# A change to a kernel

A Trainium2 kernel in Tile. Each change is traced through the code before it is run; then its result is given, and at the end why.

## The inputs

From the reference program:

~~~python
D_MODEL = 1024
BATCH = 1
SEQ = 512
DEPTH = 1
D_MIX = D_MODEL
D_RET = D_MIX // 2
D_POOL = D_MIX - D_RET
RET_HEADS = 8
RET_HEAD_DIM = D_RET // RET_HEADS
RET_CHUNK = 128
ROPE_BASE = 10000.0
POOL_WINDOWS = (2, 4, 8, 16)
POOL_GROUPS = len(POOL_WINDOWS)
POOL_GROUP_DIM = D_POOL // POOL_GROUPS
D_IN_PROJ = 4 * D_RET + D_POOL
N_EXPERTS = 32
TOP_K = 4
D_EXPERT = D_MODEL
SWIGLU_LIMIT = 7.0
SWIGLU_ALPHA = 1.702
PLE_DIM = 256
NORM_EPS = 1e-5
GN_EPS = 1e-5
CHUNK = 64
ROPE_THETA = 10000.0
RMS_EPS = 1e-6
NEG_INF = -1e30
A_HEADS = 8
A_HEAD_DIM = 64
A_WIDTH = A_HEADS * A_HEAD_DIM
IDX_HEADS = 8
IDX_DIM = 64
IDX_ROPE_DIM = 32
TOPK_MAX = 256
SPARSE_Q_BLOCK = 32
B_HEADS = 8
B_NOPE_DIM = 64
B_ROPE_DIM = 32
B_QK_DIM = B_NOPE_DIM + B_ROPE_DIM
B_V_DIM = 64
B_WIDTH = B_HEADS * B_V_DIM
Q_LORA = 384
KV_LORA = 256
DENSE_Q_BLOCK = 128
D_MIX_2 = A_WIDTH + B_WIDTH
_drawn_inputs = setup_inputs
def setup_inputs(seed=0):
    out = dict(first_inputs(seed))
    for name, value in second_inputs(seed + 1).items():
        if name != "x":
            out[name + "_2"] = value
    return out
def setup_inputs(seed=0):
    import zlib
    import numpy as np
    out = dict(_drawn_inputs(seed))
    spreads = {}
    factors = {'expert_b_gate_up': 5.548,
     'expert_b_down': 6.203,
     'norm_ple_w': 8.0,
     'norm_gain_2': 6.672,
     'a_q_norm_2': 8.0,
     'a_k_norm_2': 8.0,
     'b_q_latent_norm_2': 8.0,
     'b_kv_latent_norm_2': 8.0,
     'b_q_norm_2': 8.0,
     'b_k_norm_2': 8.0}
    for name, (base, spread) in spreads.items():
        noise = np.random.default_rng([zlib.crc32(name.encode()), seed]).standard_normal(out[name].shape)
        drawn = base * np.exp(spread * noise) if base else spread * noise
        out[name] = __import__('jax').numpy.asarray(drawn.astype(out[name].dtype))
    for name, factor in factors.items():
        out[name] = (out[name] * factor).astype(out[name].dtype)
    return out
~~~

## The kernel

This version passes the check below. Parts that the changes do not touch are left out, as marked.

~~~python
import math
from contextlib import ExitStack
import numpy as np
import concourse.bass as bass
import concourse.tile as tile
from concourse import mybir
F32 = mybir.dt.float32
F32R = mybir.dt.float32r
BF16 = mybir.dt.bfloat16
I32 = mybir.dt.int32
U32 = mybir.dt.uint32
AF = mybir.ActivationFunctionType
ALU = mybir.AluOpType
AX = mybir.AxisListType
S = 512
D = 1024
NE = 32
TOPK = 4
CAP = 96
FEW = 64
LESS = [i >= 2 and (i % 2 == 0 or i == 31) for i in range(NE)]
NT = 4
FAR = 4096.0
# ... lines 24 to 30 stand in the diff
DENSE = 2.0
DENSE_ON = 0.7
CHOSEN = 1.5
WARM = 10
GUESS, STEP = 2667363328, 1.58454729
ORDER = ((0, 2, 4, 6, 1, 3, 5, 7), (0, 2, 1, 3, 4, 6, 5, 7), (0, 1, 2, 3, 4, 5, 6, 7))
def const_tables():
# ... lines 38 to 43 left out
    t["iota"] = np.broadcast_to(p.astype(f32), (128, 128))
# ... lines 45 to 47 left out
    t["tok"] = np.stack([t1 // 16, t1 % 16], axis=1).astype(f32)
    t["sel"] = (p[:, None] % 32 == np.arange(32)[None, :]).astype(f32)
# ... lines 50 to 54 left out
    ranks[[i for i in range(NE) if not LESS[i]] + [i for i in range(NE) if LESS[i]]] = np.arange(NE)
    t["ranks"] = np.broadcast_to(np.concatenate([ranks, ranks + NE]), (128, 2 * NE))
    t["second"] = (NE * (p[:, None] // NE)).astype(f32)
    t["caps"] = np.broadcast_to(np.where(LESS, FEW, CAP).astype(f32), (128, NE))
# ... lines 59 to 75 left out
    for k, a in t.items():
        i = 1 if k in late else 0
        a = np.asarray(a, f32).reshape(128, -1)
        parts[i].append(a)
# ... lines 80 to 96 left out
    tabs = []
    for d in (64, 32):
# ... lines 99 to 101 left out
        for f in (np.cos, np.sin):
            tabs.append(f(ang).astype(f32).reshape(NT, 128, half).transpose(1, 0, 2).reshape(128, -1))
# ... lines 104 to 107 left out
        self.part = part
    def tile(self, *a, **kw):
        return self.part
# ... lines 111 to 113 left out
    def tile(self, *a, **kw):
        self.pools.append(self.pools.pop(0))
        return self.pools[-1].tile(*a, **kw)
class Kern:
# ... lines 118 to 125 left out
    def next(self, ring):
        ring.append(ring.pop(0))
        return ring[-1]
# ... lines 129 to 135 left out
    def split(self, raw, k, n, dst=None, parts=1, after=None):
# ... lines 137 to 140 left out
        hi, lo = dst
# ... lines 142 to 148 left out
    def mm3(self, out, a, b, first, last):
        mm = self.nc.tensor.matmul
        mm(out, a[0], b[0], start=first, stop=False)
        mm(out, a[1], b[0], start=False, stop=False)
        mm(out, a[0], b[1], start=False, stop=last)
# ... lines 154 to 182 left out
        ps = (pool or self.tr).tile([128, n, m], F32, tag="tr", name="tr")
# ... lines 184 to 190 left out
    def split_in(self, ps, dst, sl, which="hl"):
        dh, dl = dst
        if "h" in which:
            self.nc.scalar.activation(dh[:, :, sl], ps, AF.Copy)
        if "l" in which:
            self.nc.vector.tensor_tensor(out=dl[:, :, sl], in0=ps, in1=dh[:, :, sl].bitcast(F32), op=ALU.subtract)
# ... lines 197 to 202 left out
    def tok(self, t):
        return slice(t * 128, t * 128 + 128)
    def wsrc(self, w, k0, nk, n0, n):
        return w[k0 * 128:(k0 + nk) * 128, n0:n0 + n].rearrange("(k p) n -> p k n", p=128)
    def linear(self, w, n0, n, acts, epilogue, kt=8, by_tile=False, raw=None, then=None):
# ... lines 208 to 215 left out
        for pair in ((0, 1), (2, 3)):
            ps = {t: self.mm.tile([128, 512], F32, tag="mm", name="mm") for t in pair}
            for c0 in range(0, kt, ck):
                if c0 not in res:
                    res[c0] = self.split(raw[c0], ck, n, parts=2) if raw else self.wchunk(self.wsrc(w, c0, ck, n0, n), ck, n)
                hi, lo = res[c0]
# ... lines 222 to 252 left out
    def by_tile(self, res, acts, sl, order=(0, 1)):
        ah, al = acts
        out = []
        for half in res:
            ps = self.mm.tile([128, 512], F32, tag="mm", name="mm")
            for c in order:
                hi, lo = half[c]
# ... lines 260 to 268 left out
    def run(self):
        tc, nc, I = self.tc, self.nc, self.I
        with ExitStack() as g:
            self.con = g.enter_context(tc.tile_pool(name="con", bufs=1))
            self.dr = g.enter_context(tc.tile_pool(name="dr", bufs=1, space=bass.MemoryType.DRAM))
            self.h = self.con.tile([128, NT, D], F32, name="h")
            self.hn_d = self.dr.tile([S, D], F32, name="hn_d")
# ... lines 276 to 279 left out
            with ExitStack() as a:
# ... lines 281 to 287 left out
                with ExitStack() as f:
                    Q = f.enter_context(tc.tile_pool(name="mq", bufs=2, reuse_waits="tile"))
# ... lines 290 to 295 left out
    def psum(self, f, name, mm, tr, **more):
        PS = bass.MemoryType.PSUM
        self.mm = f.enter_context(self.tc.tile_pool(name="mm" + name, bufs=mm, space=PS))
        self.tr = f.enter_context(self.tc.tile_pool(name="tr" + name, bufs=tr, space=PS))
# ... lines 300 to 339 left out
    def front(self, f):
        tc, nc, I = self.tc, self.nc, self.I
        self.psum(f, "f", 4, 4)
        P = f.enter_context(tc.tile_pool(name="fs", bufs=1))
        B8 = f.enter_context(tc.tile_pool(name="f8", bufs=4))
        A = f.enter_context(tc.tile_pool(name="fp", bufs=1))
        T2 = f.enter_context(tc.tile_pool(name="f2", bufs=2))
# ... lines 347 to 350 left out
        ps = self.tr.tile([128, 512], F32, tag="tr", name="tr")
# ... lines 352 to 357 left out
        first, last = slice(0, 512), slice(512, D)
# ... lines 359 to 398 left out
        def rope(dst, is_k):
            def ep(t, ps):
# ... lines 401 to 405 left out
                tp = self.transpose4(flat)
# ... lines 407 to 419 left out
        ys = []
# ... lines 421 to 423 left out
                ps = self.tr.tile([128, 4, 128], F32, tag="tr", name="tr")
# ... lines 425 to 438 left out
                pss = [self.tr.tile([128, 4, 128], F32, tag="tr", name="tr") for _ in range(2)]
# ... lines 440 to 446 left out
                yps = self.tr.tile([128, 8, 64], F32, tag="tr", name="tr")
# ... lines 448 to 474 left out
        def pool_mix():
# ... lines 476 to 479 left out
                ps = self.tr.tile([128, 4, 128], F32, tag="tr", name="tr")
# ... lines 481 to 492 left out
            for gi in range(4):
                ps = self.tr.tile([128, 512], F32, tag="tr", name="tr")
                nc.tensor.matmul(ps, wp[:, gi, :], pooled[:, gi, :], start=True, stop=True)
                yield
                nc.scalar.activation(ch[:, gi, :], ps, AF.Copy, scale=psc[:, gi:gi + 1])
                nc.vector.scalar_tensor_tensor(out=cl[:, gi, :], in0=ps, scalar=psc[:, gi:gi + 1], in1=ch[:, gi, :].bitcast(F32),
                                               op0=ALU.mult, op1=ALU.subtract)
        def silu(t, ps):
            gg = T2.tile([128, 512], F32, tag="v2", name="gg")
            nc.scalar.activation(gg, ps, AF.Silu, scale=rn[:, t:t + 1])
            nc.vector.tensor_tensor(out=ys[t], in0=ys[t], in1=gg, op=ALU.mult)
            self.split_in(self.transpose4(ys[t]), cd[1], self.tok(t))
# ... lines 505 to 507 left out
        nc.scalar.activation(T2.tile([128, 512], F32, tag="v2", name="early")[:, 0:1], ys[3][:, 0:1], AF.Silu)
# ... lines 509 to 518 left out
        s2 = [[R.tile([128, 1], F32, tag=f"rs{t}{j}", name="rs", bufs=1) for j in range(2)] for t in range(NT)]
        def turned(t, half):
            o = slice(512 * half, 512 * half + 512)
            yield
            ps = self.transpose4(self.h[:, t, :], 4 * half)
            nc.scalar.activation(hT[t][:, 4 * half:4 * half + 4, :], ps, AF.Copy)
            self.sumsq(self.h[:, t, o], s2[t][half])
            yield
            if half:
                nc.scalar.dma_start(self.y_d[self.tok(t), :], self.h[:, t, :])
                yield from self.router(t, hT[t], s2[t], hg[t], R)
        hg = {}
        def gained(t, half):
            o = slice(512 * half, 512 * half + 512)
            hg[t] = hg.get(t, []) + [T2.tile([128, 512], F32, tag="rt1", name="hg")]
            nc.gpsimd.tensor_tensor(out=hg[t][half], in0=self.h[:, t, o], in1=self.rgain[:, o], op=ALU.mult)
        for t in range(NT):
            for half in range(2):
                o = slice(512 * half, 512 * half + 512)
                xt = T2.tile([128, 512], F32, tag="v2", name="xt")
                nc.gpsimd.dma_start(xt, I["x"][0, self.tok(t), o])
                ps, = self.by_tile(res[half:half + 1], cat, self.tok(t))
                nc.vector.tensor_tensor(out=self.h[:, t, o], in0=ps, in1=xt, op=ALU.add)
                gained(t, half)
                self.fill(turned(t, half), 2.0)
        self.drain()
    def router_setup(self, T4):
        nc, I, c, C = self.nc, self.I, self.c, self.rp
        self.rgain = self.bcast_row(T4, I["norm_moe_w"], D, "g_moe", tag="t4")
# ... lines 548 to 554 left out
        for k in ("before", "ones", "iota"):
            self.bf[k] = C.tile([128, 128], BF16, name="b_" + k)
            nc.vector.tensor_copy(self.bf[k], c[k])
        self.by_e = C.tile([128, NT, 2, NE], F32, name="by_e")
        self.G, self.posm = self.by_e[:, :, 1], self.by_e[:, :, 0]
        self.tcols0 = C.tile([128, NT, 2, 5], BF16, name="tcols0")
        self.tokens(self.tcols0, 2)
        self.mask = C.tile([128, NT, NE], BF16, name="mask")
    def router(self, t, hT, s2, hg, T):
        nc, c = self.nc, self.c
        rb, rw, bf, mask, G = self.rb, self.rw, self.bf, self.mask, self.G
        ss = T.tile([128, 1], F32, tag="rss", name="rss")
# ... lines 567 to 574 stand in the diff
        yield
        lg = T.tile([128, NE], F32, tag="lg", name="lg")
        nc.vector.scalar_tensor_tensor(out=lg, in0=lp[:, 0:NE], scalar=rs, in1=rb, op0=ALU.mult, op1=ALU.add)
        tv = T.tile([128, 8], F32, tag="tv", name="tv")
        ti = T.tile([128, 8], U32, tag="ti", name="ti")
        nc.vector.max(out=tv, in_=lg)
        nc.vector.max_index(out=ti, in_max=tv, in_values=lg)
# ... lines 582 to 587 left out
        nc.scalar.activation(ge, tv[:, 0:4], AF.Exp, bias=nm, accum_out=gs)
# ... lines 589 to 591 left out
        nc.vector.tensor_tensor(out=eq, in0=c["iota"][:, 0:NE, None].to_broadcast([128, NE, 4]),
                                in1=tf[:, None, :].to_broadcast([128, NE, 4]), op=ALU.is_equal)
        mk = T.tile([128, NE], F32, tag="mk", name="mk")
        nc.vector.tensor_reduce(out=mk, in_=eq, op=ALU.add, axis=AX.X)
# ... lines 596 to 598 left out
        nc.vector.tensor_reduce(out=G[:, t, :], in_=eg, op=ALU.add, axis=AX.X)
        yield
        pp = self.tr.tile([128, 512], F32, tag="tr", name="tr")
        for a in range(t + 1):
            nc.tensor.matmul(pp[:, 0:NE], bf["before" if a == t else "ones"], mask[:, a, :], start=(a == 0), stop=(a == t))
# ... lines 604 to 606 left out
    def tokens(self, cols, n):
        tok = self.c["tok"].rearrange("p (a t) -> p a t", a=2)
        for t in range(NT):
            self.nc.gpsimd.tensor_copy(cols[:, t, :, 0:2], tok[:, :, t][:, None, :].to_broadcast([128, n, 2]))
    def gates(self, G, cols, n, T):
        nc = self.nc
        res = T.tile([128, NT, n], F32, tag=f"res{n}", name="res", bufs=1)
        nc.vector.tensor_copy(cols[:, :, :, 2], G)
        nc.vector.tensor_tensor(out=res, in0=G, in1=cols[:, :, :, 2], op=ALU.subtract)
        nc.vector.tensor_copy(cols[:, :, :, 3], res)
        nc.vector.tensor_tensor(out=res, in0=res, in1=cols[:, :, :, 3], op=ALU.subtract)
        nc.vector.tensor_copy(cols[:, :, :, 4], res)
    def slots(self, i0, n, T, late=None):
        for t3 in self.slots_by(i0, n, T, self.tr.tile([128, 512], F32, tag="tr", name="tr"), late):
            pass
        return t3
    def slots_by(self, i0, n, T, ps, late=None):
        nc, c = self.nc, self.c
        pre = "m" if late is None else "o"
        by, cols = (self.by_e, self.tcols0) if i0 == 0 and late is None else (self.by_i, self.tcols)
        for j in range(n):
            i = i0 + j
            for t in range(NT):
                at = by[:, t, 0, i:i + 1]
                oh = T.tile([128, 128], BF16, tag="oh", name="oh", bufs=10)
                if late is None:
                    k = 2 if LESS[i] else 1
                    row = self.bf["iota"][:, None, 0:128 // k].to_broadcast([128, k, 128 // k])
                    nc.vector.tensor_scalar(oh.rearrange("p (k m) -> p k m", k=k), row, at, None, op0=ALU.is_equal)
                else:
                    nc.vector.tensor_scalar(oh, c["iota"], float((FEW if LESS[i] else CAP) + CAP * late), at, op0=ALU.add, op1=ALU.is_equal)
# ... lines 638 to 643 left out
        gi = T.tile([128, n], I32, tag=pre + "gi", name="gi", bufs=5)
        gt = T.tile([128, n], F32, tag=pre + "gt", name="gt", bufs=5)
        nc.vector.scalar_tensor_tensor(out=v, in0=tb[:, :, 0], scalar=16.0, in1=tb[:, :, 1], op0=ALU.mult, op1=ALU.add)
        nc.vector.tensor_scalar(z, v, 0.0, c["far"], op0=ALU.is_equal, op1=ALU.mult)
        nc.vector.scalar_tensor_tensor(out=v, in0=v, scalar=-1.0, in1=z, op0=ALU.add, op1=ALU.add)
        nc.vector.tensor_copy(gi, v)
# ... lines 650 to 664 stand in the diff
        nc.vector.tensor_reduce(out=rank[:, 1:2], in_=own, op=ALU.add, axis=AX.X)
# ... lines 666 to 681 stand in the diff
        nc.vector.tensor_scalar(cf[:, 0:NE], cf[:, 0:NE], 0.0, None, op0=ALU.max)
# ... lines 683 to 697 stand in the diff
        self.psum(f, "m", 3, 1)
        two = [self.tr, f.enter_context(tc.tile_pool(name="trn", bufs=1, space=bass.MemoryType.PSUM))]
        self.tr = Turns(list(two))
        P = f.enter_context(tc.tile_pool(name="mp", bufs=1))
        T = f.enter_context(tc.tile_pool(name="mt", bufs=2))
        sel = P.tile([128, 2, NE], F32R, name="sel")
        nc.gpsimd.memset(sel.bitcast(F32), 0.0)
        self.by_i = P.tile([128, NT, 2, NE], F32, name="by_i")
        self.tcols = P.tile([128, NT, NE, 5], BF16, name="tcols")
        self.tokens(self.tcols, NE)
        bt = P.tile([128, D], F32R, name="bt")
        ys = P.tile([128, 2, D], F32, name="ys")
# ... lines 710 to 716 stand in the diff
        X = {}
        halves = [[self.wh[0].tile([128, 2, 1024], F32R, tag=tag, name=tag) for tag in ("wh", "wl")] for _ in range(2)]
        parts = [[a[:, i] for a in pair] for i in range(2) for pair in halves]
        parts += [[P.tile([128, 1024], F32R, name=f"w{k}{i}") for k in "hl"] for i in range(2)]
        self.at_tile, self.jobs = 0, []
        def job(gen, wait=0):
            j = [self.at_tile + wait, gen]
            self.jobs.append(j)
            return j
        def step_job(j):
            try:
                j[0] += next(j[1])
            except StopIteration:
                self.jobs.remove(j)
        def next_tile():
            self.at_tile += 1
            while due := [j for j in self.jobs if j[0] <= self.at_tile]:
                step_job(due[0])
        def finish(j):
            while any(j is k for k in self.jobs):
                step_job(j)
                if not two and (other := [k for k in self.jobs if k is not j]):
                    step_job(other[0])
        def bank():
            while not two:
                yield 1
            pool = two.pop(0)
            ps = pool.tile([128, 512], F32, tag="tr", name="tr")
            return ps, lambda: two.append(pool)
        def now(gen):
            for _ in gen:
                pass
        def tables(e, t3):
            for j in range(BATCHES[e]):
                tabs[e + j] = [a[:, j:j + 1] for a in t3]
        def table(e):
            ps, free = yield from bank()
            gen = self.slots_by(e, BATCHES[e], Q, ps)
            for _ in range(BATCHES[e]):
                next(gen)
                yield 1
            yield LAG
            tables(e, next(gen))
            free()
        def gather(e):
            m = FEW if LESS[e] else CAP
            nc.gpsimd.indirect_dma_start(out=xgs[LESS[e]][0:m], out_offset=None, in_=self.hn_d[:, :],
                                         in_offset=bass.IndirectOffsetOnAxis(ap=tabs[e][0][0:m], axis=0),
                                         bounds_check=S - 1, oob_is_err=False)
        def pair(m, tag):
            t = T.tile([128, 8, 2 * m], F32R, tag=f"{tag}{m}", name=tag)
            return t[:, :, 0:m], t[:, :, m:2 * m], t
        def turned(x, m, p):
            for j in range(2):
                ps, free = yield from bank()
                ps = ps[:, 0:4 * m].rearrange("p (n m) -> p n m", n=4)
                for i in range(4):
                    nc.tensor.transpose(ps[:, i, :], x[0:m, (4 * j + i) * 128:(4 * j + i + 1) * 128], c["ident"][0:m, 0:m])
                yield LAG
                for which in "hl":
                    self.split_in(ps, [a[:, 4 * j:4 * j + 4] for a in p[0:2]], slice(0, m), which)
                    yield 1
                free()
        def fetch(e, wait):
            while e not in tabs:
                yield 1
            gather(e)
            yield wait
            m = FEW if LESS[e] else CAP
            X[e] = pair(m, "x")
# ... lines 787 to 802 stand in the diff
                        for part in (hi, lo):
                            for n in range(2):
                                nc.tensor.matmul(ps[:, n, :], pair[2][:, k, :], part[:, n * 512:n * 512 + 512],
                                                 start=k == 0 and part is hi, stop=k == 7 and part is lo)
# ... lines 807 to 816 stand in the diff
                for n in range(2):
                    raw = T.tile([128, 1024], F32, tag="gs", name="raw")[:, 0:512]
                    both = T.tile([128, 2, 512], F32R, tag="gs", name="both")
                    hi, lo = both[:, 0], both[:, 1]
                    nc.sync.dma_start(raw, src(k * 128, 128, n * 512, 512))
                    nc.scalar.activation(hi, raw, AF.Copy)
                    nc.vector.tensor_tensor(out=lo, in0=raw, in1=hi.bitcast(F32), op=ALU.subtract)
                    self.mm3(ps[:, n, :], (pair[0][:, k, :], pair[1][:, k, :]), (hi, lo), first and k == 0, last and k == 7)
# ... lines 825 to 831 left out
        def clamped(ps, half, p):
            gu = ps.rearrange("p a (m s) -> p (a m) s", s=2)
            gt, up = (T.tile([CAP, 512], F32, tag=tag, name=tag) for tag in ("ag", "au"))
# ... lines 835 to 840 left out
            tp, free = yield from bank()
            tp = tp[:, 0:4 * CAP].rearrange("p (n m) -> p n m", n=4)
            for i in range(4):
                nc.tensor.transpose(tp[:, i, :], up[:, i * 128:(i + 1) * 128], c["ident"][0:CAP, 0:CAP])
            yield LAG
            for which in "hl":
                self.split_in(tp, [a[:, 4 * half:4 * half + 4] for a in p[0:2]], slice(0, CAP), which)
                yield 1
            free()
        def folded(ps, half, p):
            gs = T.tile([128, 2, 512], F32, tag="gs", name="gs")
            nc.scalar.activation(gs, ps, AF.Copy)
            yield 1
            v = gs.rearrange("p a (m s) -> p (a m) s", s=2)
            tp, free = yield from bank()
            tp = tp.rearrange("p (n m) -> p n m", n=8)
            for s in range(2):
                for b in range(4):
                    nc.tensor.matmul(tp[:, 4 * s + b, :], v[:, b * 128:b * 128 + 128, s], c["fold"], start=True, stop=True)
            yield LAG
            gt, up = (T.tile([128, 4, FEW], F32, tag=tag, name=tag) for tag in ("ag", "au"))
            clamp, gelu, mul = glu(gt, up)
            clamp(tp[:, 0:4], tp[:, 4:8])
            free()
# ... lines 865 to 869 left out
            for which in "hl":
                self.split_in(up, [a[:, 4 * half:4 * half + 4] for a in p[0:2]], slice(0, FEW), which)
                yield 1
        def scatter(ps, gate, rows, n=1):
            self.n += 1
            m = ps.shape[0]
            y = ys[0:m, self.n % 2, :]
            nc.scalar.activation(y, ps.rearrange("p a n -> p (a n)"), AF.Copy, scale=gate[0:m])
# ... lines 878 to 881 left out
        at = {}
        def expert(e):
            if e < 2:
                return bass.ds(e, 1)
            if e not in at:
                at[e] = nc.values_load(self.order[0:1, e:e + 1], engines=[mybir.EngineType.SP], min_val=0, max_val=NE - 1)
            return bass.ds(at[e], 1)
        J = {}
        def gate_up(e, half):
            few = LESS[e]
            finish(J[e, "x"])
            ps = self.mm.tile([128 if few else CAP, 2, 512], F32, tag="mm", name="mm")
            def bias(n, first):
                r = FEW if few else CAP
                nc.tensor.matmul(ps[0:r, n, :], sel[:, half, e:e + 1].to_broadcast([128, r]),
                                 bt[:, n * 512:n * 512 + 512], start=first, stop=False)
            ex = expert(e)
            yield from chunks(lambda r, n: wgu[ex, r:r + n, half * 1024:half * 1024 + 1024], ps, X[e], () if few else raws, bias, few)
            if half == 0:
                A[e] = pair(FEW if few else CAP, "a")
            J[e, half] = job((folded if few else clamped)(ps, half, A[e]), LAG)
        def down(e):
            few = LESS[e]
            finish(J[e, 0])
            ps = self.mm.tile([128 if few else CAP, 2, 512], F32, tag="mm", name="mm")
            ex = expert(e)
            for k in chunks(lambda r, n: wdn[ex, r:r + n, :], ps, A[e], few=few):
                yield
                if k == 3:
                    finish(J[e, 1])
            def out():
                scatter(ps, tabs[e][1], tabs[e][0], 2 if few else 1)
                yield 0
            job(out(), LAG)
        def overflow():
            rounds = -(-(S - FEW) // CAP)
            gi_d = self.dr.tile([rounds, CAP, NE], I32, name="gi_d")
            gt_d = self.dr.tile([rounds, CAP, NE], F32, name="gt_d")
            most = nc.values_load(self.beyond[0:1, NE:NE + 1], min_val=0, max_val=S)
            with tc.If(most > 0):
                for r in range(rounds):
                    for e0 in range(0, NE, 8):
                        gi, gt = self.slots(e0, 8, Q, r)
                        for d, a in ((gi_d, gi), (gt_d, gt)):
                            nc.sync.dma_start(d[r, :, e0:e0 + 8], a[0:CAP])
                with tc.For_i(0, NE, 1) as i:
                    here = nc.values_load(self.beyond[0:1, bass.ds(i, 1)], min_val=0, max_val=S)
                    es = bass.ds(nc.values_load(self.order[0:1, bass.ds(i, 1)], min_val=0, max_val=NE - 1), 1)
                    for r in range(rounds):
                        with tc.If(here > CAP * r):
                            gi = T.tile([CAP, 1], I32, tag="rgi", name="ogi")
                            gt = T.tile([CAP, 1], F32, tag="rgt", name="ogt")
                            for d, a in ((gi_d, gi), (gt_d, gt)):
                                nc.sync.dma_start(a, d[r, :, bass.ds(i, 1)])
                            x = T.tile([128, 1024], F32, tag="gs", name="ox")[0:CAP]
                            nc.gpsimd.memset(x, 0.0)
                            nc.gpsimd.indirect_dma_start(out=x, out_offset=None, in_=self.hn_d[:, :],
                                                         in_offset=bass.IndirectOffsetOnAxis(ap=gi[:, 0:1], axis=0),
                                                         bounds_check=S - 1, oob_is_err=False)
                            xp = pair(CAP, "x")
                            now(turned(x, CAP, xp))
                            ap = pair(CAP, "a")
                            for half in range(2):
                                ps = self.mm.tile([CAP, 2, 512], F32, tag="mm", name="mm")
                                cols = slice(half * 1024, half * 1024 + 1024)
                                pieces(lambda a, n, b, m: wgu[es, a:a + n, half * 1024 + b:half * 1024 + b + m].rearrange("o a n -> (o a) n"),
                                       ps, xp, True, True)
                                b = ys[0:CAP, 0, :]
                                row = I["expert_b_gate_up"][0, es, cols]
                                nc.sync.dma_start(b, row.to_broadcast([CAP, 1024]))
                                nc.vector.tensor_tensor(out=b, in0=ps.rearrange("p a n -> p (a n)"), in1=b, op=ALU.add)
                                now(clamped(b.rearrange("p (a n) -> p a n", a=2), half, ap))
                            ps = self.mm.tile([CAP, 2, 512], F32, tag="mm", name="mm")
# ... lines 955 to 961 stand in the diff
                nc.sync.dma_start(y[r:r + NE], I["expert_b_down"][0])
            rows = P.tile([128, NT], I32, name="rows")
            for t in range(NT):
                nc.vector.tensor_scalar(rows[:, t:t + 1], c["far"], 128.0 * t - FAR - 1, None, op0=ALU.add)
            tp, free = yield from bank()
            for t in range(NT):
                g4 = T.tile([128, 4, NE], F32, tag="g4", name="g4")
                nc.vector.tensor_copy(g4, self.G[:, t, None, :].to_broadcast([128, 4, NE]))
                yield 1
                nc.tensor.transpose(tp[:, self.tok(t)], g4.rearrange("p a e -> p (a e)"), c["ident"])
            yield LAG
            nc.scalar.activation(gT, tp, AF.Copy)
            nc.scalar.activation(bs, y, AF.Copy)
            yield 1
            for r in (32, 96):
                q = slice(r, r + NE)
                nc.vector.tensor_tensor(out=gT[q], in0=tp[q], in1=gT[q].bitcast(F32), op=ALU.subtract)
            free()
            yield 1
            nc.vector.tensor_tensor(out=bs[64:128], in0=y[64:128], in1=bs[64:128].bitcast(F32), op=ALU.subtract)
            yield 1
            for t in range(NT):
                for n in range(2):
                    ps, free = yield from bank()
                    nc.tensor.matmul(ps, gT[:, self.tok(t)], bs[:, n * 512:n * 512 + 512], start=True, stop=True)
                    yield 3
                    nc.scalar.activation(y[:, n * 512:n * 512 + 512], ps, AF.Copy)
                    free()
                nc.gpsimd.indirect_dma_start(out=self.y_d[:, :], out_offset=bass.IndirectOffsetOnAxis(ap=rows[:, t:t + 1], axis=0),
# ... lines 991 to 1011 stand in the diff
                if after is not None:
# ... lines 1013 to 1031 stand in the diff
            if self.at_tile >= ALONE and next(few, 0) != 0:
                next_tile()
        for _ in few:
# ... lines 1035 to 1040 stand in the diff
        self.psum(f, "b", 3, 1)
        self.st = f.enter_context(tc.tile_pool(name="stb", bufs=3, space=PS))
        self.po = f.enter_context(tc.tile_pool(name="po", bufs=1, space=PS))
        X = f.enter_context(tc.tile_pool(name="bx", bufs=1, reuse_waits="tile"))
        pt = X.tile([128, NT, 256], F32, tag="xh0", name="pt")
        nc.sync.dma_start(pt, I["p"][0, 0].rearrange("(t p) n -> p t n", p=128))
        wp = X.tile([128, 2, 1024], F32, tag="xl0", name="wp")
        nc.sync.dma_start(wp, self.wsrc(I["ple_proj_w"][0], 0, 2, 0, 1024))
        php = X.tile([128, 2, 2, S], F32R, tag="xl1", name="php")
        wph = X.tile([128, 2, 1024], F32R, tag="xh1", name="wph")
        xd, acts = self.halves(X, "x2")
        s2 = X.tile([128, NT], F32, name="s2")
        with ExitStack() as g:
            self.embed(g, xd, acts, pt, wp, wph, php, s2)
        self.attention(f, X, acts, s2)
    def embed(self, f, xd, acts, pt, wp, wph, php, s2):
# ... lines 1057 to 1059 left out
        T2 = f.enter_context(tc.tile_pool(name="e2", bufs=2, reuse_waits="tile"))
        self.junk = B8.tile([128, D], BF16, name="junk2")
        def inverse(x, eps, tag):
            ss = T2.tile([128, 1], F32, tag=tag, name=tag)
            self.sumsq(x, ss)
            return self.rsqrt(ss, 1, T2, eps, 1.0 / D)
        def projected(pp):
            ph, pl = php[:, 0], php[:, 1]
            flat = pt.rearrange("p t n -> p (t n)")
            for j in range(2):
                ps = self.transpose4(flat, 4 * j, pool=self.st)
                for a in range(2):
                    sl = slice(256 * j, 256 * j + 256)
                    q = ps.rearrange("p (t k) m -> p k t m", k=2)[:, a]
                    o = ph[:, a, sl].rearrange("p (t m) -> p t m", t=2)
                    nc.scalar.activation(o, q, AF.Copy)
                    nc.vector.tensor_tensor(out=pl[:, a, sl].rearrange("p (t m) -> p t m", t=2), in0=q, in1=o.bitcast(F32), op=ALU.subtract)
            lo = [T2.tile([128, D], F32R, tag="xn", name="wpl") for _ in range(2)]
            nc.scalar.activation(wph, wp, AF.Copy)
            for k in range(2):
                nc.vector.tensor_tensor(out=lo[k], in0=wp[:, k, :], in1=wph[:, k, :].bitcast(F32), op=ALU.subtract)
            for t in range(NT):
                sl = self.tok(t)
                for n in range(2):
                    nn = slice(512 * n, 512 * n + 512)
                    ps = self.mm.tile([128, 512], F32, tag="mm", name="mm")
                    for k in range(2):
                        self.mm3(ps, (ph[:, k, sl], pl[:, k, sl]), (wph[:, k, nn], lo[k][:, nn]), k == 0, k == 1)
                    self.evac(pp[:, t, nn], ps)
        def routed(t):
            nc.sync.dma_start(h[:, t, :], self.y_d[self.tok(t), :])
        def gather(t):
            ht = h[:, t, :]
            y = T4.tile([128, D], F32, tag="t4", name="y")
            nc.vector.tensor_tensor(out=y, in0=ht, in1=gp, op=ALU.mult)
            self.turn_in(y, xd, t, pool=self.st)
            rs[t] = inverse(ht, 1e-5, "ss")
        def gated(t, halves=(0, 1)):
            ht = h[:, t, :]
            for half in halves:
                o = slice(512 * half, 512 * half + 512)
                ps, = self.by_tile(res[half:half + 1], acts, self.tok(t))
                sg = T2.tile([128, 512], F32, tag="sg", name="sg")
                nc.scalar.activation(sg, ps, AF.Sigmoid, scale=rs[t])
                nc.vector.tensor_tensor(out=sg, in0=sg, in1=pp[:, t, o], op=ALU.mult)
                nc.vector.tensor_tensor(out=ht[:, o], in0=ht[:, o], in1=sg, op=ALU.add)
        def normed(t):
            ht = h[:, t, :]
            xn = T2.tile([128, D], F32, tag="xn", name="xn")
# ... lines 1109 to 1115 left out
        rs = {}
# ... lines 1117 to 1137 left out
    def attention(self, f, X, acts, s2):
        tc, nc, I, c = self.tc, self.nc, self.I, self.c
        P = f.enter_context(tc.tile_pool(name="bp", bufs=1, reuse_waits="tile"))
        slots = [f.enter_context(tc.tile_pool(name=f"b8{i}", bufs=1, reuse_waits="tile")) for i in range(7)]
        T2 = f.enter_context(tc.tile_pool(name="b2", bufs=2, reuse_waits="tile"))
        def big(slot, shape, name, dt=F32):
            return slots[slot].tile(shape, dt, tag="b8", name=name)
# ... lines 1145 to 1182 left out
        def ep_qi(t, ps):
# ... lines 1184 to 1188 left out
            tp = self.transpose4(o.rearrange("p h d -> p (h d)"))
# ... lines 1190 to 1193 left out
        def latent(x, n, gain, dh, dl, t):
# ... lines 1195 to 1197 left out
            rs = self.rsqrt(ss, 1, T2, 1e-6, 1.0 / n)
            o = T2.tile([128, 512], F32, tag="v2", name="lat", bufs=3)
            nc.vector.scalar_tensor_tensor(out=o[:, 0:n], in0=x, scalar=rs, in1=gain, op0=ALU.mult, op1=ALU.mult)
            tp = self.transpose4(o, 0, n // 128)
            nc.scalar.activation(dh[:, :, self.tok(t)], tp, AF.Copy)
            nc.vector.tensor_tensor(out=dl[:, :, self.tok(t)], in0=tp, in1=dh[:, :, self.tok(t)].bitcast(F32), op=ALU.subtract)
        def ep_ki(t, ps):
# ... lines 1205 to 1210 left out
            tp = self.transpose4(o.rearrange("p a d -> p (a d)"), 0, 1)
# ... lines 1212 to 1229 left out
                    ps = self.st.tile([128, 512], F32, tag="tr", name="tr")
# ... lines 1231 to 1255 left out
        def stream(tiles):
# ... lines 1257 to 1266 left out
                    scores[g] = ps = self.st.tile([128, 512], F32, tag="tr", name="tr")
# ... lines 1268 to 1270 left out
            for g, ((i, hs, _, v, vcol, out), grp, first, last) in enumerate(groups):
# ... lines 1272 to 1286 left out
                tp = self.transpose4(e, 0, nb, pool=self.st)
# ... lines 1288 to 1310 left out
        def ep_uq(qbT):
            def ep(t, ps):
                x = held(None, ps, 384)[:, 0:384].rearrange("p (h d) -> p h d", h=4)
                rs = unit(x, 96, t)
# ... lines 1315 to 1321 left out
        def ep_ukv(kbT, vb):
            def ep(t, ps):
                x = held(None, ps, 512).rearrange("p (h d) -> p h d", h=4)
                nc.scalar.activation(vb[:, t, :].rearrange("p (h d) -> p h d", h=4), x[:, :, 64:128], AF.Copy)
                rs = unit(x[:, :, 0:64], 64, t, krs[:, t:t + 1])
# ... lines 1327 to 1337 left out
        def dense(hf, qbT, kbT):
            def score(dst, hd, i, nk):
                nc.tensor.matmul(dst, qbT[0:100, hd, self.tok(i)], kbT[0:100, hd, 0:nk], start=True, stop=True)
            lo = 512 + 256 * hf
            return stream([(i, range(4), score, vb, lambda hd: slice(256 * hf + 64 * hd, 256 * hf + 64 * hd + 64),
                            om[:, i, lo:lo + 256]) for i in range(NT)])
        def ep_a(dst, tabs):
            def ep(t, ps):
# ... lines 1346 to 1351 left out
                rs = self.rsqrt(ss, 8, T2, 1e-6, 1.0 / 64)
# ... lines 1353 to 1356 left out
                tp = self.transpose4(o.rearrange("p h d -> p (h d)"))
# ... lines 1358 to 1387 left out
        first = dense(0, qb0, kb0)
# ... lines 1389 to 1391 left out
        self.drain(first)
# ... lines 1393 to 1426 left out
        ps = self.tr.tile([128, 4, 128], F32, tag="tr", name="tr")
# ... lines 1428 to 1435 left out
def kernel(**inputs):
# ... lines 1437 to 1439 left out
    tables, cols = const_tables()
# ... lines 1441 to 1449 left out
~~~

## The check

Each version is built for the chip and then run in the instruction-level simulator with its race detector on. The run must end, and the outputs must be finite and agree with the reference within bounds. A version can fail by a data race, a semaphore race, a deadlock, NaN or inf, wrong values, a read of memory that it has not written, or a refusal by the build. The simulator fills memory that was never written with NaN and refuses most reads of bytes that still belong to an earlier tile. Tile gives a tile its slot at its first write; tiles of one tag take their slots in the order in which the code first writes them, while other ready work may be reordered; a deadlock over slots is found when the kernel is built.

## Change 1, to the kernel above

~~~diff
--- before.py
+++ after.py
@@ -24,7 +24,7 @@
 NEG = 2.0 ** 100
 SENT = 3.0e38
 BATCHES = {0: 2, 2: 2, **{i: 4 for i in range(4, NE, 4)}}
-ALONE, LAG = 24, 5
+ALONE, LAG = 32, 5
 TURN = (0, 1, 3, 2)
 CHOOSE = 1.3
 CHOOSE_ON = 1.0
@@ -567,8 +567,9 @@
         nc.vector.tensor_tensor(out=ss, in0=s2[0], in1=s2[1], op=ALU.add)
         rs = self.rsqrt(ss, 1, T, 1e-5, 1.0 / D)
         for j in range(2):
-            nc.scalar.activation(hg[j], hg[j], AF.Copy, scale=rs)
-            nc.scalar.dma_start(self.hn_d[self.tok(t), 512 * j:512 * j + 512], hg[j])
+            o = slice(512 * j, 512 * j + 512)
+            nc.scalar.activation(self.h[:, t, o], hg[j], AF.Copy, scale=rs)
+            nc.scalar.dma_start(self.hn_d[self.tok(t), o], self.h[:, t, o])
         lp = self.tr.tile([128, 512], F32, tag="tr", name="tr")
         for k in range(8):
             nc.tensor.matmul(lp[:, 0:NE], hT[:, k, :], rw[:, k, :], start=(k == 0), stop=(k == 7))
@@ -650,15 +651,16 @@
         nc.vector.tensor_tensor(out=gt, in0=tb[:, :, 2], in1=tb[:, :, 3], op=ALU.add)
         nc.vector.tensor_tensor(out=gt, in0=gt, in1=tb[:, :, 4], op=ALU.add)
         yield gi, gt
-    def arrange(self, P, T, sel):
+    def arrange(self, P, T, sel, bank):
         nc, c = self.nc, self.c
-        cp = self.tr.tile([128, 512], F32, tag="tr", name="tr")
+        cp, free = yield from bank()
         for t in range(NT):
             nc.tensor.matmul(cp[:, 0:NE], self.bf["ones"], self.mask[:, t, :], start=(t == 0), stop=(t == NT - 1))
         key = P.tile([128, NE], F32, name="key")
         own = P.tile([128, NE], F32, name="own")
         rank = P.tile([128, 3], F32, name="rank")
         nc.vector.scalar_tensor_tensor(out=key, in0=cp[:, 0:NE], scalar=float(NE), in1=c["key"], op0=ALU.mult, op1=ALU.add)
+        free()
         nc.vector.tensor_tensor(out=own, in0=key, in1=c["sel"], op=ALU.mult)
         nc.vector.tensor_reduce(out=rank[:, 0:1], in_=own, op=ALU.add, axis=AX.X)
         nc.vector.tensor_scalar(own, key, rank[:, 0:1], None, op0=ALU.is_gt)
@@ -666,16 +668,20 @@
         for half in range(2):
             q = slice(64 * half, 64 * half + 64)
             nc.vector.tensor_scalar(sel[q, half], c["ranks"][q, 0:NE], rank[q, 1:2], None, op0=ALU.is_equal)
+        yield 1
         nc.vector.tensor_tensor(out=rank[:, 2:3], in0=rank[:, 1:2], in1=c["second"], op=ALU.add)
         perm = P.tile([64, 2 * NE], F32, name="perm")
         nc.vector.tensor_scalar(perm, c["ranks"][0:64], rank[0:64, 2:3], None, op0=ALU.is_equal)
-        kp = self.tr.tile([128, 512], F32, tag="tr", name="tr")
+        kp, free = yield from bank()
         nc.tensor.matmul(kp[:, 0:NE], rank[0:NE, 0:1].to_broadcast([NE, 128]), perm[0:NE, 0:NE], start=True, stop=True)
+        yield 2
         ki = P.tile([128, NE], I32, name="ki")
         nc.vector.tensor_copy(ki, kp[:, 0:NE])
+        free()
         self.order = P.tile([128, NE], I32, name="order")
         nc.vector.tensor_scalar(self.order, ki, NE - 1, NE - 1, op0=ALU.bitwise_and, op1=ALU.bitwise_xor)
         nc.vector.tensor_scalar(ki, ki, 5, 1023, op0=ALU.logical_shift_right, op1=ALU.bitwise_and)
+        yield 1
         cf = P.tile([128, NE + 1], F32, name="cf")
         nc.vector.tensor_copy(cf[:, 0:NE], ki)
         nc.vector.tensor_tensor(out=cf[:, 0:NE], in0=cf[:, 0:NE], in1=c["caps"], op=ALU.subtract)
@@ -683,15 +689,21 @@
         nc.vector.tensor_reduce(out=cf[:, NE:NE + 1], in_=cf[:, 0:NE], op=ALU.max, axis=AX.X)
         self.beyond = P.tile([128, NE + 1], I32, name="beyond")
         nc.vector.tensor_copy(self.beyond, cf)
-        tp = self.tr.tile([128, 512], F32, tag="tr", name="tr")
+        tp, free = yield from bank()
         for t in range(NT):
             nc.tensor.transpose(tp[0:64, self.tok(t)], self.by_e[:, t].rearrange("p a e -> p (a e)"), c["ident"])
+        yield 2
         bt = T.tile([128, S], F32, tag="ag", name="by_t")[0:64]
         nc.scalar.activation(bt, tp[0:64, :], AF.Copy)
-        bp = self.tr.tile([128, NT, 2, NE], F32, tag="tr", name="tr")
+        free()
+        yield 1
+        bp, free = yield from bank()
+        bp = bp[:, 0:2 * NT * NE].rearrange("p (t a e) -> p t a e", t=NT, a=2)
         for t in range(NT):
             nc.tensor.matmul(bp[:, t].rearrange("p a e -> p (a e)"), bt[:, self.tok(t)], perm, start=True, stop=True)
+        yield 2
         nc.vector.tensor_copy(self.by_i, bp)
+        free()
         self.gates(self.by_i[:, :, 1], self.tcols, NE, T)
     def moe(self, f, Q):
         tc, nc, I, c = self.tc, self.nc, self.I, self.c
@@ -710,7 +722,7 @@
         braw = ys[:, 0, :]
         for r in range(0, 128, NE):
             nc.scalar.dma_start(braw[r:r + NE], I["expert_b_gate_up"][0][:, r // 64 * D:r // 64 * D + D])
-        xgs = [P.tile([CAP, D], F32, name=f"xg{i}") for i in range(2)]
+        xgs = [P.tile([128, D], F32, name=f"xg{i}") for i in range(2)]
         for x in xgs:
             nc.gpsimd.memset(x, 0.0)
         tabs = {}
@@ -787,16 +799,13 @@
             yield from turned(xgs[LESS[e]], m, X[e])
         A = {}
         def chunks(src, ps, pair, raw=(), bias=None, few=False):
-            if bias is not None and not few:
-                for n in range(2):
-                    bias(n, True)
             for c0 in range(0, 8, 2):
                 w = raw.pop(0) if raw else self.load(src(c0 * 128, 256).rearrange("o (k p) n -> p (o k) n", p=128), 2, 1024)
                 for kk in range(2):
                     k = c0 + kk
                     hi, lo = self.next(parts)
                     if raw:
-                        nc.vector.tensor_copy(hi[:, 0:1], tabs[0][1])
+                        nc.vector.tensor_copy(hi[:, 0:1], first[:, NT - 1, 0:1])
                     nc.scalar.activation(hi, w[:, kk], AF.Copy)
                     nc.vector.tensor_tensor(out=lo, in0=w[:, kk], in1=hi.bitcast(F32), op=ALU.subtract)
                     if few:
@@ -807,10 +816,13 @@
                                 if bias is not None and k == 0 and part is hi:
                                     bias(n, False)
                     else:
+                        if bias is not None and k == 7:
+                            for n in range(2):
+                                bias(n, False)
                         for x, part in ((pair[0], hi), (pair[1], hi), (pair[0], lo)):
                             for n in range(2):
                                 nc.tensor.matmul(ps[:, n, :], x[:, k, :], part[:, n * 512:n * 512 + 512],
-                                                 start=bias is None and k == 0 and x is pair[0] and part is hi, stop=k == 7 and part is lo)
+                                                 start=k == 0 and x is pair[0] and part is hi, stop=k == 7 and part is lo)
                     yield k
         def pieces(src, ps, pair, first, last):
             for k in range(8):
@@ -955,7 +967,7 @@
                             pieces(lambda a, n, b, m: wdn[es, a:a + n, b:b + m].rearrange("o a n -> (o a) n"), ps, ap, True, True)
                             scatter(ps, gt, gi)
         def gated_bias():
-            y = T.tile([128, 1536], F32, tag=f"a{CAP}", name="yb")[:, 0:D]
+            y = xgs[0]
             bs = T.tile([128, 1536], F32R, tag=f"x{CAP}", name="bs")
             gT, bs = bs[:, D:1536], bs[:, 0:D]
             for r in range(0, 128, NE):
@@ -991,21 +1003,35 @@
                                              in_=y, in_offset=None, bounds_check=S - 1, oob_is_err=False, compute_op=ALU.add)
                 yield 5
         ne = self.ne
-        self.gates(self.G[:, :, 0:2], self.tcols0, 2, T)
-        tables(0, self.slots(0, BATCHES[0], Q))
-        gather(0)
-        nc.vector.tensor_copy(bt[:, 0:1], tabs[0][1])
-        nc.scalar.activation(bt, braw, AF.Copy)
-        for r in (32, 96):
-            q = slice(r, r + NE)
-            nc.vector.tensor_tensor(out=bt[q], in0=braw[q], in1=bt[q].bitcast(F32), op=ALU.subtract)
-        self.arrange(P, T, sel)
+        first = P.tile([128, NT, CAP], F32, name="first")
+        for t in range(NT):
+            nc.vector.tensor_scalar(first[:, t], c["iota"][:, 0:CAP], self.by_e[:, t, 0, 0:1], None, op0=ALU.is_equal)
+        X[0] = pair(CAP, "x")
+        xp = self.mm.tile([128, 2, 512], F32, tag="mm", name="mm")
+        for t in range(NT):
+            for k in range(8):
+                nc.tensor.matmul(xp[:, k // 4, k % 4 * CAP:k % 4 * CAP + CAP], self.h[:, t, k * 128:k * 128 + 128], first[:, t],
+                                 start=t == 0 and k % 4 == 0, stop=t == NT - 1 and k % 4 == 3)
+        for j in range(2):
+            self.split_in(xp[:, j, 0:4 * CAP].rearrange("p (n m) -> p n m", n=4), [a[:, 4 * j:4 * j + 4] for a in X[0][0:2]], slice(0, CAP))
+        def startup():
+            order = self.arrange(P, T, sel, bank)
+            next(order)
+            yield 1
+            nc.scalar.activation(bt, braw, AF.Copy)
+            for r in (32, 96):
+                q = slice(r, r + NE)
+                nc.vector.tensor_tensor(out=bt[q], in0=braw[q], in1=bt[q].bitcast(F32), op=ALU.subtract)
+                yield 1
+            raws.append(early(8, ys))
+            self.gates(self.G[:, :, 0:2], self.tcols0, 2, T)
+            yield from table(0)
+            yield from order
+            yield from table(2)
         def early(i, dst):
             nc.sync.dma_start(dst, self.wsrc(wgu[i // 8], 2 * (i % 4), 2, 1024 * (i // 4 % 2), 1024))
             return dst
         raws = [early(i, self.next(self.wr).tile([128, 2, 1024], F32, tag="wr", name="wr")) for i in range(8)]
-        overflow()
-        raws.append(early(8, ys))
         def stream(es):
             for e, after in zip(es, es[1:] + [None]):
                 at = es.index(e)
@@ -1013,19 +1039,17 @@
                     J[after, "x"] = job(fetch(after, 16))
                 if not LESS[e] and 4 * (at // 2) + 4 in BATCHES and at % 2 == 0:
                     job(table(4 * (at // 2) + 4))
+                if not LESS[e] and after is None:
+                    job(gated_bias(), 2)
                 yield from gate_up(e, 0)
                 if at and after is not None:
                     yield from down(es[at - 1])
-                if not LESS[e] and at == len(es) - 2:
-                    job(gated_bias())
                 yield from gate_up(e, 1)
             for e in es[-2:]:
                 yield from down(e)
-        X[0] = pair(CAP, "x")
-        now(turned(xgs[0], CAP, X[0]))
         J[0, "x"] = None
-        job(table(2))
-        J[2, "x"] = job(fetch(2, 6))
+        job(startup())
+        J[2, "x"] = job(fetch(2, 8))
         many, few = (stream([i for i in range(ne) if LESS[i] == k]) for k in (False, True))
         for _ in many:
             next_tile()
@@ -1035,6 +1059,7 @@
             next_tile()
         while self.jobs:
             next_tile()
+        overflow()
     def back(self, f):
         tc, nc, I, c = self.tc, self.nc, self.I, self.c
         PS = bass.MemoryType.PSUM
~~~

### Trace

1. Hunks in diff order.
 - `ALONE` 24 to 32: the tile count after which `few` is interleaved.
 - `router`: the scaled `hg[j]` goes into `self.h[:, t, o]`, and that slice is sent to `hn_d`.
 - `arrange`: becomes a generator that takes PSUM through `bank()`, frees it and yields. It touches tags "tr" and "ag", `sel`, `order`, `beyond`, `by_i` and `tcols`.
 - `xgs`: from [96, 1024] to [128, 1024].
 - `chunks`: the wide bias matmuls move to k == 7, `start` moves to k == 0, and the ordering copy reads `first`.
 - `gated_bias`: `y` becomes `xgs[0]`.
 - Startup: `first`, `X[0]` by one-hot matmuls into `xp` (tag "mm"), and a job `startup()` that holds `arrange`, the `bt` split, `early(8, ys)`, the gates, `table(0)` and `table(2)`.
 - `stream`: `gated_bias` starts at the last wide expert. `overflow()` moves to the end.

2. Router. Does overwriting `self.h` lose the residual? `nc.scalar.dma_start(self.y_d[self.tok(t), :], self.h[:, t, :])` precedes `yield from self.router(...)`, so the old value is read first in program order and the write is a tracked WAR. Both `gained(t, half)` calls and the transposes of half 0 and half 1 come before the router of tile t. Later, `routed` reloads `h` from `y_d`. The residual survives.

3. `xp`. Shape [128, 2, 512] F32 is two banks; "mm" has 3 buffers, hence 6 banks, plus one each for the two "tr" pools: 8. Columns for k%4 = 0..3 start at 0, 96, 192 and 288 and end at 384, inside 512.
 For t = 0: k = 0 starts bank 0, and k = 1, 2, 3 have no start and find clear bits, so they overwrite. k = 4 starts bank 1. For t = 1..3 all add. The Trainium skill's PSUM page allows this: the start flag only on the first matmul in the bank, with disjoint columns. The last, t = 3 and k = 7, stops bank 1.
 Operands: `self.h` [128 tokens, 128] and `first[:, t]` [128, 96], both F32 in SBUF, give [128, 96]. `first` compares `iota` with `by_e[:, t, 0, 0:1]`, the same test as `oh` for expert 0, so the slot numbering matches, and empty slots sum to zero. Legal and right.

4. `chunks`. With k == 0, x is pair[0] and part is hi, `start` is true for n = 0 and n = 1, each its own bank. At k == 7 the bias adds with `start=first` = False, before the last `stop`. Order inside the sum does not matter beyond rounding. At k = 7 of the first wide half, have `sel` and `bt` been written in program order? `sel` is written in the first segment of `arrange` and `bt` in the first steps of `startup`; step 6 gives the tiles. The read `first[:, NT - 1, 0:1]` uses a tile written before `many` runs.

5. Job list before the first tile. `job(startup())` gets due time 0, then `job(fetch(2, 8))` with 0. `for _ in many` first runs `stream` up to its first yield. There e = 0, at = 0 and after = 1, so `J[1, "x"] = job(fetch(1, 16))` is appended with due time 0.
 Next line: `if not LESS[e] and 4 * (at // 2) + 4 in BATCHES and at % 2 == 0`. LESS[0] is False because `i >= 2` fails; 4 * 0 + 4 = 4, and `range(4, NE, 4)` puts 4 in BATCHES; 0 % 2 == 0. So `job(table(4))` is appended, due time 0. The list is startup, fetch(2), fetch(1), table(4).

6. First `next_tile()`, at_tile = 1. `due[0]` is startup at 0. It runs `next(order)`: `bank()` pops one of two pools, `cp` is filled and used for `key`, `free()` returns it, and `sel` is written, then `yield 1`. Startup yields 1, due 1, still due. It runs the `bt` activation and the r = 32 subtract, yields 1, due 2. Startup stops for this tile. fetch(2) and fetch(1) each find no entry in `tabs` and step 0, 1, 2. This also closes the question of step 4: `bt` is finished at tile 2 and k = 7 is issued later.

7. Still at_tile = 1: table(4) is due at 0. Could the bank hold it back? `two` contains both pools again after the `free()` after `key`, so `bank()` returns at once. It makes `self.slots_by(4, 4, Q, ps)` and calls `next(gen)`.
 Inside, `i0 == 0` is false, so `by, cols = (self.by_i, self.tcols)`. For j = 0, t = 0 the scalar is `at = by[:, t, 0, i:i + 1]` with i = 4, and since LESS[4] is true the wide branch is not the concern: `nc.vector.tensor_scalar(oh.rearrange(...), row, at, None, op0=ALU.is_equal)` is issued with `at` in `by_i`.

8. Who writes `by_i` before that? `self.by_i = P.tile(...)` only names it. The only printed write is `nc.vector.tensor_copy(self.by_i, bp)` at the end of `arrange`. In `startup`, `arrange` is resumed by `yield from order`, after `yield from table(0)`. table(0) takes two yields of 1 and a `yield LAG` of 5, so `arrange` resumes around tile 9 or 10, and several more yields precede the copy.
 In the old code `self.arrange(P, T, sel)` ran to its end before any job existed, so table(4) always followed it. Does anything printed in `table` wait for `arrange`? `fetch` has `while e not in tabs`, but `table` has only `bank()`. No guard exists.

9. Can later steps of table(4) be rescued by the scheduler? Dependencies follow program order, and the reads are issued before the write. With j = 0..3 at tiles 1 to 4 or so, all 16 scalar reads precede the write of `by_i`. The gate columns 2 to 4 of `tcols` are likewise written only by `self.gates(self.by_i[:, :, 1], self.tcols, NE, T)`, at the end of `arrange`. `tokens` wrote only columns 0:2. So this is a read of a never-written tile on every schedule. Finite output cannot be reached first, since the very first read is of those bytes.

10. Remaining places. `finish(J[1, "x"])` comes at about tile 16, and table(0) finishes near tile 10 because one pool is left beside table(4), so that loop ends. `y = xgs[0]` in `gated_bias` is now 128 rows, which the [128, 1024] shape fits; its write after the last wide gather and transpose is tracked. `bp[:, 0:2 * NT * NE]` is 256 columns of the bank and reshapes to [128, 4, 2, 32], matching `by_i`. `overflow()` at the end still finds `order`, `beyond` and `by_i`. `xgs` gain rows but no bytes per partition.

11. Weighing. The residual, the one-hot gather and the moved bias hold up. The certain fault is the job order: table(4) steps at tile 1 and reads `by_i` about ten tiles before `arrange` writes it. It comes before any wrong table or output could be compared. The forecast is a refusal for a read of memory that was never written, with wrong values from garbage tables only as the alternative if such a read were let through.

Verdict before the run: it reads memory that it has not written, or goes out of bounds (chance of passing: 4 in 100).

### Result

The version read memory that it had not written, or went out of bounds.

~~~text
RuntimeError: Attempt to read data for sbuf tensor by_i_1883 (id: 247) accessed memory that's potentially conflicting with
  - st3_750 (line 428, 
~~~

## Trying a fix

Steps 7 and 8 found it: `by_i_1883` (id 247) is the never-written `self.by_i` that table(4) reads; line 428 belongs to `st3_750`, earlier holder of those bytes, where the message is cut. Later tables need a wait for `tabs[2]`, filled only after `arrange`.

~~~diff
--- before.py
+++ after.py
@@ -763,4 +763,6 @@
                 tabs[e + j] = [a[:, j:j + 1] for a in t3]
         def table(e):
+            while e > 2 and 2 not in tabs:
+                yield 1
             ps, free = yield from bank()
             gen = self.slots_by(e, BATCHES[e], Q, ps)
~~~

Only table(4) and later tables wait, before taking a bank; table(0) reads `by_e`, and table(2) follows `arrange` inside `startup`. Table 4 should end near tile 26 to 35, before `finish` asks for experts 4 or 5. The new risk is bank turns: `finish` steps only `other[0]`, which is `startup` while that lives, so it should progress. Left-out yields and a second hidden fault remain the doubt. Chance of passing: 77 in 100.

The patched version passed the check.

The run confirms that the guard in `table` removes the refused read and shows no second fault; the patched version was not run on a chip. It cures the fault. `table(4)` gives up its overlap with `startup` and also waits for `table(2)`, more than `by_i` needs; by the printed code a flag set after `yield from order` would do. The forecast's "`finish` steps only `other[0]`" is false: `step_job(j)` comes first in each round, and `other[0]` is stepped only when no bank is free.

## Why change 1 failed

Tile takes dependencies from the order in which the code issues accesses, so a read issued before its only write gets no wait for that write; the check then refuses most reads of bytes that still belong to an earlier tile, this one included.

Before the change, the straight-line call of `arrange` stood ahead of every `job(...)`, so program order alone protected these lines.

By the code a chip would be harmed (not run): the tables for experts 4 to 7 would be built from stale bytes.

The trace in hindsight. The forecast was right, by the real cause; steps 7 and 8 decided it, after the job list of step 5. One number is false: step 11's "about ten tiles before `arrange` writes it" counts only to the resumption of `arrange` at tile 10. Yields of 2, 1, 2, 1 and 2 stand between that point and the copy into `by_i`, so by the yields alone the write comes at about tile 18. The order of read and write, and so the verdict, is unchanged. Step 9's "j = 0..3 at tiles 1 to 4 or so" is loose: table(4) steps twice at tile 1, so the four fall at tiles 1, 1, 2 and 3. Of step 11's "memory that was never written", the message shows the other form: bytes potentially still of an earlier tile. The pass of the patched version supports, in the simulator, the one-hot gather into `xp`, the bias at k == 7 and `y = xgs[0]`, none of them tested alone. Step 10's "is tracked" for `xgs[0]` gave no job order.

To carry over. When straight-line setup becomes a generator job, list every job and every line of the main stream that can run before the setup's writes are issued, and check that each one reading the setup's tiles is held until the write is issued, by a guard or by its place in the order.
